# A change to a kernel

A Trainium2 kernel in raw Bass. Each change is traced through the code before it is run; then its result is given, and at the end why.

## The inputs

From the reference program:

~~~python
D_MODEL = 1024
BATCH = 1
SEQ = 2048
DEPTH = 1
DEC_BATCH = 8
DEC_SEQ = 16
PAST_LEN = 1024
CHUNK = 64
HEAD_DIM = 64
N_HEADS_A = 8
N_HEADS_B = 8
WIDTH_A = N_HEADS_A * HEAD_DIM
WIDTH_B = N_HEADS_B * HEAD_DIM
MIX_WIDTH = WIDTH_A + WIDTH_B
Q_BLOCK = 128
LEFT_CHUNKS = 8
LEFT_REACH = LEFT_CHUNKS * CHUNK
BAND = LEFT_REACH + CHUNK
REL_CLIP = 128
D_FF = -(-(8 * D_MODEL) // (3 * 256)) * 256
D_IN = 3 * WIDTH_A + N_HEADS_A + 3 * WIDTH_B
EPS = 1e-6
SCALE = HEAD_DIM ** -0.5
kernel_name = "hymba_fox_chunkband_stream_encoder"
_drawn_inputs = setup_inputs
def setup_inputs(seed: int = 0) -> dict:
    key = jax.random.key(seed)
    ks = jax.random.split(key, 20)
    nrm = jax.random.normal
    f32 = jnp.float32
    b_len = min(LEFT_REACH, PAST_LEN)
    gain = lambda k, n: 1.0 + 0.05 * nrm(k, (DEPTH, n), f32)
    return {
        "x_prompt": nrm(ks[0], (BATCH, SEQ, D_MODEL), f32),
        "x_sample": nrm(ks[1], (DEC_BATCH, DEC_SEQ, D_MODEL), f32),
        "cache_a_k": nrm(ks[2], (DEPTH, DEC_BATCH, PAST_LEN, N_HEADS_A, HEAD_DIM), f32),
        "cache_a_v": nrm(ks[3], (DEPTH, DEC_BATCH, PAST_LEN, N_HEADS_A, HEAD_DIM), f32),
        "cache_a_logf": jax.nn.log_sigmoid(4.0 + nrm(ks[4], (DEPTH, DEC_BATCH, PAST_LEN, N_HEADS_A), f32)),
        "cache_b_k": nrm(ks[5], (DEPTH, DEC_BATCH, b_len, N_HEADS_B, HEAD_DIM), f32),
        "cache_b_v": nrm(ks[6], (DEPTH, DEC_BATCH, b_len, N_HEADS_B, HEAD_DIM), f32),
        "norm_mix_pre": gain(ks[7], D_MODEL),
        "w_in": nrm(ks[8], (DEPTH, D_MODEL, D_IN), f32) * D_MODEL ** -0.5,
        "b_forget": 4.0 + 0.5 * nrm(ks[9], (DEPTH, N_HEADS_A), f32),
        "rel_bias": 0.1 * nrm(ks[10], (DEPTH, N_HEADS_B, 2 * REL_CLIP + 1), f32),
        "gain_out_a": gain(ks[11], WIDTH_A),
        "gain_out_b": gain(ks[12], WIDTH_B),
        "w_out": nrm(ks[13], (DEPTH, MIX_WIDTH, D_MODEL), f32) * MIX_WIDTH ** -0.5,
        "norm_mix_post": gain(ks[14], D_MODEL),
        "norm_ffn_pre": gain(ks[15], D_MODEL),
        "w_gate": nrm(ks[16], (DEPTH, D_MODEL, D_FF), f32) * D_MODEL ** -0.5,
        "w_up": nrm(ks[17], (DEPTH, D_MODEL, D_FF), f32) * D_MODEL ** -0.5,
        "w_down": nrm(ks[18], (DEPTH, D_FF, D_MODEL), f32) * D_FF ** -0.5,
        "norm_ffn_post": gain(ks[19], D_MODEL),
    }
def setup_inputs(seed=0):
    import zlib
    import numpy as np
    out = dict(_drawn_inputs(seed))
    spreads = {}
    factors = {}
    for name, (base, spread) in spreads.items():
        noise = np.random.default_rng([zlib.crc32(name.encode()), seed]).standard_normal(out[name].shape)
        drawn = base * np.exp(spread * noise) if base else spread * noise
        out[name] = __import__('jax').numpy.asarray(drawn.astype(out[name].dtype))
    for name, factor in factors.items():
        out[name] = (out[name] * factor).astype(out[name].dtype)
    return out
~~~

## The kernel

This version passes the check below. Parts that the changes do not touch are left out, as marked.

~~~python
import concourse.bass as bass
from concourse import mybir
from collections import namedtuple
from contextlib import ExitStack
F32 = mybir.dt.float32
F32R = mybir.dt.float32r
ALU = mybir.AluOpType
ACT = mybir.ActivationFunctionType
AX = mybir.AxisListType
ds = bass.ds
P = 128
D = 1024
KD = D // P
SEQ = 2048
NB, NQ = 8, 16
PAST_A, PAST_B = 1024, 512
TOK = SEQ + NB * NQ
NT = TOK // P
H, HD = 8, 64
GW = H * HD
FF = 2816
NJ = FF // P
# ... lines 23 to 27 left out
def f32(ap):
    return ap.bitcast(F32)
class Mem:
    def __init__(self, nc, ctx, tag, keep):
        self.nc, self.ctx, self.tag, self.keep, self.sems = nc, ctx, tag, keep, []
    def sb(self, name, shape, dt=F32):
        return self.ctx.enter_context(self.nc.sbuf_tensor(f"{self.tag}_{name}", shape, dt))
    def ps(self, name, shape):
        return self.ctx.enter_context(self.nc.psum_tensor(f"{self.tag}_{name}", shape, F32))
    def sem(self, name):
        s = self.keep.enter_context(self.nc.semaphore(f"{self.tag}_{name}"))
        self.sems.append(s)
        return s
# ... lines 41 to 58 left out
def front(nc, t, keep, neg_c):
# ... lines 60 to 81 left out
    with ExitStack() as ctx:
# ... lines 83 to 134 left out
        with nc.Block() as block:
            @block.sync
            def _(sp):
                def load_x(c):
                    if c >= NT:
                        return
                    if c >= NX:
                        sp.wait_ge(s_xl, c - NX + 1)
                        sp.wait_ge(s_sq, c - NX + 1)
                    sp.dma_start(xr[c % NX], t["xT"][:, :, c * P:(c + 1) * P]).then_inc(s_xr[c % NX], 16)
# ... lines 145 to 310 left out
            def _(act):
# ... lines 312 to 332 left out
                def evict(q, c):
# ... lines 334 to 338 left out
                    nc.scalar.activation(vo[n % 2][:], pv[n % 2][:, 0:CW], ACT.Copy, scale=rcol[:, c:c + 1]).then_inc(s_ve, 1)
                    if q == 0:
                        nc.scalar.activation(fcol[:, c, :], pv[n % 2][:, CW:WX], ACT.Copy, scale=rcol[:, c:c + 1]).then_inc(s_fe, 1)
                def lf_out(r):
# ... lines 343 to 348 left out
                    nc.scalar.activation(lfc[:, :w], pz[r][0:H, :w], ACT.Copy).then_inc(s_lc, 1)
                    if r < NR - 1:
                        if r >= 1:
                            act.wait_ge(s_scan, r)
                        nc.scalar.activation(nlf[:, :w], pz[r][0:H, :w], ACT.Copy, scale=-1.0).then_inc(s_nl, 1)
# ... lines 354 to 380 left out
            def _(dve):
# ... lines 382 to 431 left out
                def caches():
# ... lines 433 to 437 left out
                    nc.vector.tensor_scalar(css, css, -1.0, None, ALU.mult).then_inc(s_css, 1)
                def z_out(q, i):
# ... lines 440 to 445 left out
                    nc.vector.tensor_tensor(zo[n % NZO][:, :w], pz[b][:, :w], rb[:, t0:t0 + w], ALU.mult).then_inc(s_ze, 1)
# ... lines 447 to 459 left out
                def diagonal(c):
# ... lines 461 to 465 left out
                    nc.vector.tensor_scalar(red[c % 2][:], eye[:], rcol[:, c:c + 1], None, ALU.mult).then_inc(s_dg, 1)
                dve.wait_ge(s_rel, 16)
                nc.vector.tensor_copy(ext[:, 0:P - 1], rel[:, 2 * CLIP:].to_broadcast([H, P - 1])).then_inc(s_ext, 1)
                nc.vector.tensor_copy(ext[:, P - 1:], rel[:, ::-1]).then_inc(s_ext, 1)
                near = PAST_B + NQ - 1 - CLIP
                nc.vector.tensor_copy(ext2[:, 0:near], rel[:, 2 * CLIP:].to_broadcast([H, near])).then_inc(s_ext, 1)
# ... lines 472 to 482 left out
                dve.wait_ge(s_skew, 16 * (P // 16))
                for q in range(NV, NS):
                    for i in range(2 * NBK):
# ... lines 486 to 491 stand in the diff
NKA, NKB = PAST_A // P, PAST_B // P
def all_jobs():
    out = [("fox", p, i) for p in range(NPAIR // 2) for i in range(QB)]
    band = [("band", p, i) for p in range(NPAIR // 2, NPAIR) for i in range(QB)]
    every = len(band) // NST
    for x, job in enumerate(band):
# ... lines 498 to 501 left out
JOBS = all_jobs()
NJOB = len(JOBS)
PAIR_AT = [JOBS.index(("fox" if p < NPAIR // 2 else "band", p, 0)) for p in range(NPAIR)]
# ... lines 505 to 509 left out
def job_tiles(n):
    kind, p, i = JOBS[n]
    if kind == "stream":
        return list(range(stream_keys(p) + 1))
    return list(range(max(0, i - 4) if kind == "band" else 0, i + 1))
# ... lines 515 to 541 left out
def value_order(order):
# ... lines 543 to 547 left out
            out[n, g] = held[:k]
            held = held[k:] + [(n, g)]
    out["rest"] = held
# ... lines 551 to 557 stand in the diff
    M0 = counted(min(len(job_groups(n)[-1]), 2) for n in range(NJOB) if JOBS[n][0] == "fox")
    ORDER = attend_order()
    VALUES = value_order(ORDER)
# ... lines 561 to 565 left out
    WIDE = PAIR_AT[NPAIR // 2]
# ... lines 567 to 576 left out
        return LONGS[n][0], LONGS[n][1 if len(LONGS[n]) > 1 else 0]
    with ExitStack() as ctx:
        m = Mem(nc, ctx, "att", keep)
# ... lines 580 to 587 stand in the diff
        bb = [m.sb(f"bb{u}", [P, 2, SEQ]) for u in range(2)]
        sx = [m.sb(f"sx{u}", [P, 2, SEQ]) for u in range(NSX)]
        pts = [m.sb(f"pts{u}", [P, 2, 4, P]) for u in range(NPT)]
        ot = m.sb("ot", [P, P])
# ... lines 592 to 604 left out
        S = [[m.ps(f"s{e}{u}", [P, 512]) for u in range(2)] for e in range(2)]
# ... lines 606 to 609 left out
        bt = [sx[u][:, 1, 5 * P:5 * P + LMAX] for u in (1, 0)]
        qr = [sx[u][:, 0, LMAX:LMAX + GW].rearrange("p (c t) -> p c t", c=CH) for u in (1, 0)]
        kn = [sx[2][:, 0, LMAX:LMAX + GW].rearrange("p (c t) -> p c t", c=CH),
# ... lines 613 to 618 stand in the diff
        s_v = [m.sem(f"v{u}") for u in range(2)]
        s_b = [m.sem(f"bias{u}") for u in range(2)]
        s_b0 = m.sem("bias_first")
        s_v0 = m.sem("v_first")
        s_os = [m.sem(f"o_stored{u}") for u in range(NOS)]
        (s_pool, s_mk, s_hi, s_lo, s_sc, s_bi, s_ex, s_tr, s_ca, s_cd, s_pv, s_ot, s_to, s_rc, s_ev, s_es, s_st, s_rd, s_far, s_near, s_brel) = (
            m.sem(n) for n in (
                "pool_consts", "masked_bias", "split_high", "split_low", "scores", "biased", "exp", "turned", "copied_act",
                "copied_dve", "pv", "stream_o", "stream_turned", "recips", "evicted", "stream_evicted", "sums_turned", "recips_stored", "far_in", "near_in", "tables"))
# ... lines 628 to 634 left out
        def fox(p):
            return p < NPAIR // 2
        def rows(p):
            return (0, 128 * p) if fox(p) else (2 * GW, 128 * (p - NPAIR // 2))
        def splits_at(n):
            kind, p, i = JOBS[n]
            return [8 * (p + 1) + i - 4] if kind != "stream" and p + 1 < NPAIR and 4 <= i < 12 else []
# ... lines 642 to 665 left out
        with nc.Block() as block:
            @block.sync
            def _(sp):
                def load_raw(x):
                    p, c = x // 8, CHUNKS[x % 8]
                    base, off = rows(p)
# ... lines 672 to 677 left out
                def load_v(p):
                    u = p % 2
                    if p >= 2:
                        sp.wait_ge(s_pv, T0[PAIR_AT[p - 1]])
                    sp.dma_start(vv[u][:], t["v"][0:SEQ, p * P:(p + 1) * P].rearrange("(a p) c -> p a c", p=P)).then_inc(s_v[u], 16)
                def load_bias(p):
                    u = p % 2
                    if p >= 2:
                        sp.wait_ge(s_bi, 2 * S0[PAIR_AT[p - 1]])
                    for e in range(2):
                        sp.dma_start(bb[u][:, e, :], neg_c[2 * p + e:2 * p + e + 1, :].to_broadcast([P, SEQ])).then_inc(s_b[u], 16)
                def store(n):
                    kind, p, i = JOBS[n]
                    evicted(sp, n)
                    if kind == "stream":
                        band, b = divmod(p, NB)
# ... lines 694 to 697 left out
                def load_queries(band):
                    r0 = band * 2 * GW
                    sp.wait_ge(s_tr, T0[WIDE - 2 + 2 * band])
                    sp.dma_start(qr[band], t["zT"][r0:r0 + GW, SEQ:].rearrange("(c p) t -> p c t", p=P)).then_inc(l_q[band], 16)
                    sp.wait_ge(s_tr, T0[WIDE - 1 + band])
                    sp.dma_start(kn[band], t["zT"][r0 + GW:r0 + 2 * GW, SEQ:].rearrange("(c p) t -> p c t", p=P)).then_inc(l_q[band], 16)
                def load_keys(s):
                    band, b = divmod(s, NB)
                    keys = t["cache_bk"] if band else t["cache_ak"]
                    for h in range(stream_keys(s) // 4):
                        x = HALVES.index((s, h))
                        if x < 2:
                            sp.wait_ge(s_bi, 2 * S0[WIDE])
                        else:
                            ps, ph = HALVES[x - 2]
                            sp.wait_ge(s_sc, S0[STREAM_AT[ps]] + ph + 1)
                        sp.dma_start(kr[x % 2], keys[b][:, :, h * 512:(h + 1) * 512]).then_inc(l_k[x % 2], 16)
                def load_table(s):
                    band, b = divmod(s, NB)
                    if band == 0:
                        if s >= 2:
                            sp.wait_ge(s_bi, 2 * S0[STREAM_AT[s - 2] + 1])
                        else:
                            sp.wait_ge(s_tr, T0[WIDE - 2 + 2 * s])
                        sp.dma_start(bt[s % 2], t["csum"][b * H:(b + 1) * H, None, :].to_broadcast([H, NQ, LMAX])).then_inc(l_b[s % 2], 16)
                    elif b == 0:
                        sp.wait_ge(s_bi, 2 * S0[STREAM_AT[s - 2] + 1])
# ... lines 725 to 730 left out
                def load_values(s):
                    band, b = divmod(s, NB)
                    vals = t["cache_bv"] if band else t["cache_av"]
                    for h in range(stream_keys(s) // 4):
                        x = HALVES.index((s, h))
                        if x < 2:
                            sp.wait_ge(s_bi, 2 * S0[WIDE])
# ... lines 738 to 744 left out
                    sp.dma_start(vnew[0:NQ], t["v"][SEQ + b * NQ:SEQ + (b + 1) * NQ, band * GW:(band + 1) * GW]).then_inc(l_n, 16)
                def load_first(c0, c1, b_sem, v_sem):
                    for e in range(2):
                        sp.dma_start(bb[0][:, e, c0:c1], neg_c[e:e + 1, c0:c1].to_broadcast([P, c1 - c0])).then_inc(b_sem, 16)
# ... lines 749 to 758 left out
                sp.dma_start(far[:], bass.AP(rbd.tensor, rbd.offset + 2 * CLIP, [[0, P], [2 * CLIP + 1, H]]),
                             allow_slow_non_contiguous=True).then_inc(s_far, 16)
                for h in range(H):
                    walk = bass.AP(sk.tensor, sk.offset + h * P * 3 * P + P - 1, [[3 * P - 1, P], [1, 2 * P]])
                    sp.dma_start(brel[:, h, 3 * P:5 * P], walk).then_inc(s_near, 16)
                for n in range(NJOB):
                    kind, p, i = JOBS[n]
                    if kind != "stream" and p + 1 < NPAIR:
# ... lines 767 to 780 left out
                    if n - 1 in STREAM_AT and JOBS[n - 1][1] + 1 < NST:
                        load_values(JOBS[n - 1][1] + 1)
                        if JOBS[n - 1][1] + 2 < NST:
# ... lines 784 to 789 stand in the diff
                sp.wait_ge(s_rc, 1)
                sp.dma_start(recips.rearrange("(u p) q -> p u q", p=P), inverse).then_inc(s_rd, 16)
                for u in range(NOS):
# ... lines 793 to 795 left out
            def _(pool):
# ... lines 797 to 799 left out
                nc.gpsimd.affine_select(out=mask[:], in_=mask[:], compare_op=ALU.is_ge, fill=NEG, base=0,
                                        pattern=[[-1, P]], channel_multiplier=1).then_inc(s_pool, 1)
                nc.gpsimd.affine_select(out=eye[:], in_=eye[:], compare_op=ALU.not_equal, fill=1.0, base=0,
                                        pattern=[[-1, P]], channel_multiplier=1).then_inc(s_pool, 1)
                pool.wait_ge(s_pool, 4)
                def masked(n):
                    kind, p, i = JOBS[n]
# ... lines 807 to 817 left out
                    if 4 <= i < 12:
                        pool.wait_ge(s_bi, 2 * S0[n - 2])
                    if n == 12:
                        pool.wait_ge(s_dc, 1)
                    if i > 12:
                        pool.wait_ge(s_bi, 2 * S0[n])
                    nc.gpsimd.tensor_tensor(out[:, :, w - P:], bb[u][:, :, i * P:(i + 1) * P],
                                            mask[:, None, :].to_broadcast([P, 2, P]), ALU.add).then_inc(s_mk, 1)
# ... lines 826 to 843 left out
                def band_table():
                    pool.wait_ge(s_far, 16)
                    nc.gpsimd.tensor_copy(brel[:, :, 0:3 * P], far[:, :, None].to_broadcast([P, H, 3 * P])).then_inc(s_brel, 1)
# ... lines 847 to 852 left out
                def split(x):
# ... lines 854 to 859 left out
                    if p >= 2:
                        pool.wait_ge(s_sc, S0[PAIR_AT[p - 1]])
                    if c >= 4:
                        nc.gpsimd.tensor_scalar(part[:], part[:], SCALE, None, ALU.mult).then_inc(s_psc, 1)
# ... lines 864 to 885 left out
            def _(pe):
                def stream_score(n, g):
                    s = JOBS[n][1]
                    band, b = divmod(s, NB)
                    k = S0[n] + g
                    c0, w = pieces(s)[g]
                    if g == 0:
                        pe.wait_ge(s_qb, s + 1)
                        pe.wait_ge(l_q[band], 32)
# ... lines 895 to 903 left out
                    last.then_inc(s_sc, 1)
                def score(n, g):
                    kind, p, i = JOBS[n]
# ... lines 907 to 926 left out
                    last.then_inc(s_sc, 1)
# ... lines 928 to 976 left out
                def values(n, g):
                    kind, p, i = JOBS[n]
# ... lines 979 to 1030 left out
            def _(act):
# ... lines 1032 to 1040 left out
                def exps(n, e):
# ... lines 1042 to 1049 left out
                    kind, p, i = JOBS[n]
# ... lines 1051 to 1056 left out
                    nc.scalar.activation(sx[n % NSX][:, e, :w], sx[n % NSX][:, e, :w], ACT.Exp, bias=nm[n % NSX][:, e:e + 1],
                                         scale=-1.0, accum_out=total).then_inc(s_ex, 1)
# ... lines 1059 to 1084 left out
            def _(dve):
# ... lines 1086 to 1119 left out
                def block_queries(s):
                    band, b = divmod(s, NB)
                    if s % NB == 0:
                        dve.wait_ge(l_q[band], 32)
                    if s >= 2:
                        dve.wait_ge(s_sc, S0[STREAM_AT[s - 2] + 1])
# ... lines 1126 to 1130 left out
                def stream_biased(n, g):
# ... lines 1132 to 1134 left out
                    dve.wait_ge(s_sc, k + 1)
# ... lines 1136 to 1147 left out
                def biased(n, g):
                    kind, p, i = JOBS[n]
# ... lines 1150 to 1158 left out
                    dve.wait_ge(s_sc, k + 1)
# ... lines 1160 to 1194 left out
                def stream_outward(n):
# ... lines 1196 to 1201 left out
                    nc.vector.scalar_tensor_tensor(ot[:], po[n % 2][:, 0:P], rc[:], mine[:], ALU.mult, ALU.mult).then_inc(s_ot, 1)
# ... lines 1203 to 1210 left out
                def invert_sums():
                    dve.wait_ge(s_st, 1)
                    dve.wait_ge(s_plo, 8 * (NPAIR - 1))
# ... lines 1214 to 1242 left out
                invert_sums()
                for x in ended:
                    evict(x)
# ... lines 1246 to 1251 stand in the diff
        w = max(w for _, w in TWIN)
        first = ctx.enter_context(nc.sbuf_tensor("ahead_first", [P, KD * 2 * w], F32))
        second = ctx.enter_context(nc.sbuf_tensor("ahead_second", [P, 2 * KD * P], F32))
        self.hidden = first[:].rearrange("p (k t) -> p k t", k=KD)
        self.weights = second[:].rearrange("p (a k c) -> p a k c", a=2, k=KD)
        self.act = first[:, 0:NJ * P].rearrange("p (j t) -> p j t", j=NJ)
        self.down = [first[:, NJ * P + 512 * u:NJ * P + 512 * (u + 1)] for u in range(4)]
        self.down += [second[:, 512 * u:512 * (u + 1)] for u in range(4)]
        self.resid = [second[:, u * D:(u + 1) * D] for u in range(2)]
def mix_sems(m):
    NW = 4
    l_w = [m.sem(f"w{u}") for u in range(NW)]
    l_o = [m.sem(f"o{u}") for u in range(3)]
    l_r = [m.sem(f"recips{u}") for u in range(2)]
    l_x = [m.sem(f"x{u}") for u in range(3)]
    s_ahead = m.sem("ahead")
    s_gains = m.sem("gains_late")
    st1 = [m.sem(f"x1_stored{u}") for u in range(3)]
    sth = [m.sem(f"h_stored{u}") for u in range(2)]
    (s_g, s_wh, s_wl, s_c, s_on, s_sq, s_q1, s_q2, s_st, s_var, s_r, s_oh, s_ol, s_y, s_ta, s_yb, s_s1, s_v1, s_r1, s_y1, s_x1,
# ... lines 1272 to 1274 left out
    return (l_w, l_o, l_r, l_x, s_ahead, s_gains, st1, sth, s_g, s_wh, s_wl, s_c, s_on, s_sq, s_q1, s_q2, s_st, s_var, s_r, s_oh, s_ol,
            s_y, s_ta, s_yb, s_s1, s_v1, s_r1, s_y1, s_x1, s_s2, s_v2, s_r2, s_h, s_th, s_ht)
class Arena:
    def __init__(self, nc, ctx, tag, size):
        self.nc, self.tag = nc, tag
        self.base = -(-nc.sbuf_base // 32) * 32
        ctx.enter_context(nc.sbuf_tensor(f"{tag}_arena", [P, size // 4], F32))
    def at(self, name, shape, dt, offset):
        return self.nc.alloc_sbuf_tensor_at(f"{self.tag}_{name}", shape, dt, offset=self.base + offset)
XB = 4 * (KD // 2) * max(w for _, w in TWIN)
AT_WH, AT_WL, AT_SUMS = (0, 28672), (10240, 38912), 20480
AT_V, AT_RAW, AT_SR, AT_X = 49152, 57344, 65536, 83008
AT_P = AT_X + 14 * XB
# ... lines 1288 to 1294 stand in the diff
    def at(name, shape, dt, offset):
        return nc.alloc_sbuf_tensor_at(f"mix_{name}", shape, dt, offset=base + offset)
    def row(name, offset):
        return at(name, [P, D], F32, offset)
# ... lines 1299 to 1302 left out
    wh = at("wh", [P, KD, D], F32R, AT_X)
    wl = at("wl", [P, KD, D], F32R, AT_X + 32768)
# ... lines 1305 to 1312 left out
    x1 = [row(f"x1{u}", (AT_RAW + 4096, AT_WL[1] + 2048, AT_P + 384)[u]) for u in range(3)]
    y = [row(f"y{u}", (AT_WH[1] + 4096, AT_WH[0] + 4096)[u]) for u in range(2)]
    xr = [row(f"xr{u}", (AT_V, AT_WH[1], AT_SUMS + 4096)[u]) for u in range(3)]
# ... lines 1316 to 1322 stand in the diff
    s1, r1, s2, r2 = ([tiny(f"{n}{u}", 1) for u in range(2)] for n in ("s1", "r1", "s2", "r2"))
    (X0, X1), (Y0, Y1), (Z0, Z1), (W0, W1) = bank
    py = [[X0, Y0], [Z0, W0]]
    ph = [X1, Y1]
    pq = Z1
    (l_w, l_o, l_r, l_x, s_ahead, s_gains, st1, sth, s_g, s_wh, s_wl, s_c, s_on, s_sq, s_q1, s_q2, s_st, s_var, s_r, s_oh, s_ol,
     s_y, s_ta, s_yb, s_s1, s_v1, s_r1, s_y1, s_x1, s_s2, s_v2, s_r2, s_h, s_th, s_ht) = sems
# ... lines 1330 to 1333 left out
    def sync(sp):
        def load_o(x):
            if x >= 3:
                sp.wait_ge(s_ol, x - 2)
                sp.wait_ge(s_sq, x - 2)
            sp.dma_start(o[x % 3][:], mixed(t)[x]).then_inc(l_o[x % 3], 16)
        def load_recips(x):
            if x * P >= SEQ:
                return
            if x >= 2:
                sp.wait_ge(s_on, x - 1)
            for e in range(2):
                rows = recips[(2 * x + e) * KD:(2 * x + e + 1) * KD, :]
                sp.dma_start(rs[x % 2][64 * e:64 * e + 64], rows[None].to_broadcast([64, KD, P])).then_inc(l_r[x % 2], 16)
        def load_x(x):
            if x >= 3:
                sp.wait_ge(s_x1, x - 2)
            sp.dma_start(xr[x % 3][:], t["x"][x * P:(x + 1) * P, :]).then_inc(l_x[x % 3], 16)
        def load_ahead():
# ... lines 1353 to 1355 left out
                sp.wait_ge(sth[u], 16 * len(range(u, tiles, 2)))
            sp.dma_start(ahead.weights, t["w_gu"][0]).then_inc(s_ahead, 16)
            for c in range(0, KD, KD // 2):
# ... lines 1359 to 1374 stand in the diff
            sp.wait_ge(s_x1, x + 1)
            sp.dma_start(t["x1"][x * P:(x + 1) * P, :], x1[x % 3][:]).then_inc(st1[x % 3], 16)
        def store_h(x):
            sp.wait_ge(s_ht, x + 1)
            sp.dma_start(t["hT"][:, :, x * P:(x + 1) * P], ht[x % 2][:]).then_inc(sth[x % 2], 16)
        for x in range(NT):
            if real(x + 1):
                load_x(x + 1)
            if real(x + 3):
                load_o(x + 3)
                load_recips(x + 3)
# ... lines 1386 to 1392 left out
    def scalar(act):
        def high(x):
# ... lines 1395 to 1397 left out
            nc.scalar.activation(oh[x % 2][:], o[x % 3][:], ACT.Copy).then_inc(s_oh, 1)
# ... lines 1399 to 1403 left out
        def group_a(x, c):
# ... lines 1405 to 1408 left out
            nc.scalar.activation(ta[c][:], py[c][0][:], ACT.Copy, scale=r[x % 2][:, 0:1]).then_inc(s_ta, 1)
# ... lines 1410 to 1415 left out
        def second_sum(x):
# ... lines 1417 to 1420 left out
            nc.scalar.activation(h[x % 2][:], x1[x % 3][:], ACT.Square, accum_out=s2[x % 2][:]).then_inc(s_s2, 1)
        def hidden(x):
# ... lines 1423 to 1425 left out
            nc.scalar.activation(h[x % 2][:], x1[x % 3][:], ACT.Copy, scale=r2[x % 2][:, 0:1]).then_inc(s_h, 1)
        for e in range(2):
            rows = recips[e * KD:(e + 1) * KD, :]
            act.dma_start(rs[0][64 * e:64 * e + 64], rows[None].to_broadcast([64, KD, P])).then_inc(l_r[0], 16)
# ... lines 1430 to 1436 stand in the diff
                squares(0)
        for x in range(NT - 1):
            high(x + 1)
# ... lines 1440 to 1448 left out
    def gpsimd(pool):
# ... lines 1450 to 1453 left out
        nc.gpsimd.affine_select(out=eye[:], in_=eye[:], compare_op=ALU.not_equal, fill=1.0, base=0,
                                pattern=[[-1, P]], channel_multiplier=1).then_inc(s_c, 1)
        pool.wait_ge(s_c, 4)
        def scaled(x):
# ... lines 1458 to 1464 left out
            nc.gpsimd.tensor_tensor(o[x % 3][:], o[x % 3][:], rs[x % 2][:], ALU.mult).then_inc(s_on, 1)
# ... lines 1466 to 1473 left out
        for sem in later:
# ... lines 1475 to 1494 left out
    def tensor(pe):
# ... lines 1496 to 1509 left out
        def product(x, c, g):
# ... lines 1511 to 1514 left out
            for k in range(g * HK, (g + 1) * HK):
                if x == 0 and c == 0:
                    pe.wait_ge(s_wl, k + 1)
# ... lines 1518 to 1536 left out
    def vector(dve):
# ... lines 1538 to 1547 left out
        def variance(x):
# ... lines 1549 to 1552 left out
            nc.vector.tensor_scalar(ss[x % 2][:], pq[:, c0:c0 + 4].rearrange("p (g n) -> p g n", g=2)[:, :, 0], 1.0 / GW, EPS,
                                    ALU.mult, ALU.add).then_inc(s_var, 1)
        def group_b(x, c):
# ... lines 1556 to 1559 left out
            nc.vector.scalar_tensor_tensor(y[x % 2][:, c * HALF:(c + 1) * HALF], py[c][1][:], r[x % 2][:, 1:2], ta[c][:],
                                           ALU.mult, ALU.add).then_inc(s_yb, 1)
        def hidden(x):
# ... lines 1563 to 1565 left out
            for c in range(2):
                last = nc.vector.tensor_tensor(ht[x % 2][:, 4 * c:4 * c + 4, :],
                                               ph[c][:].rearrange("p (k t) -> p k t", k=4),
                                               g_ffn[:, 4 * c:4 * c + 4, None].to_broadcast([P, 4, P]), ALU.mult)
            last.then_inc(s_ht, 1)
        def resid(x):
            dve.wait_ge(s_s1, x + 1)
            nc.vector.tensor_scalar(s1[x % 2][:], s1[x % 2][:], 1.0 / D, EPS, ALU.mult, ALU.add).then_inc(s_v1, 1)
        def resid_add(x):
            dve.wait_ge(s_r1, x + 1)
            nc.vector.scalar_tensor_tensor(y[x % 2][:], y[x % 2][:], r1[x % 2][:, 0:1], g_post[:], ALU.mult, ALU.mult).then_inc(s_y1, 1)
# ... lines 1577 to 1581 left out
            nc.vector.tensor_tensor(x1[x % 3][:], y[x % 2][:], xr[x % 3][:], ALU.add).then_inc(s_x1, 1)
        def second(x):
            dve.wait_ge(s_s2, x + 1)
            nc.vector.tensor_scalar(s2[x % 2][:], s2[x % 2][:], 1.0 / D, EPS, ALU.mult, ALU.add).then_inc(s_v2, 1)
# ... lines 1586 to 1592 stand in the diff
        group_sum(0)
        dve.wait_ge(s_gains, 32)
        for x in range(NT - 1):
            if real(x - 1):
                group_b(x - 1, 1)
            variance(x)
# ... lines 1599 to 1610 left out
def up_sems(m):
    st = [m.sem(f"a_stored{u}") for u in range(2)]
    l_w = [m.sem(f"weights{u}") for u in range(2)]
    h0, ht, h3, h6, l0, lt, l3, l6 = (m.sem(f"w_{a}_{b}") for a in ("high", "low") for b in ("first", "sums", "lower", "up"))
# ... lines 1615 to 1617 left out
    return (st, l_w, h0, ht, h3, h6, l0, lt, l3, l6, l_h, s_t, s_sp, s_sd, s_hh, s_hl, s_pr, s_p1, s_add, s_g1, s_g2, s_a), m.sems
def down_sems(m, st_y):
    l_d = [m.sem(f"down_weights{u}") for u in range(8)]
    s_first = m.sem("first_high")
    s_low = m.sem("a_low_pool")
    l_x = [m.sem(f"x1{u}") for u in range(2)]
    (l_a, s_g, s_wh, s_wl, s_used, s_ah, s_al, s_y, s_ev, s_ss, s_vv, s_rr, s_sc, s_out, s_pw) = (m.sem(n) for n in (
# ... lines 1625 to 1631 stand in the diff
    NX = 7
    HALF = 512
    NM = 2 * NT
    NPY = 4
    LATE_W = 16
    act_t = nc.dram_tensor("mid_act", (P, NJ, TOK), F32, kind="Internal").ap()
    with ExitStack() as ctx:
        m = Mem(nc, ctx, "ffn", None)
        arena = Arena(nc, ctx, "ffn", FFN_BYTES)
        at = arena.at
        wr = [ahead.weights, at("wr1", [P, 2, KD, P], F32, AT_RAW)[:]]
        tr = at("tr", [P, 4, HK, P], F32, AT_SUMS)
        wh = [at(f"wh{u}", [P, 5, HK, P], F32R, AT_WH[u]) for u in range(2)]
        wl = [at(f"wl{u}", [P, 5, HK, P], F32R, AT_WL[u]) for u in range(2)]
        vh = at("vh", [P, 2, HK, P], F32R, AT_V)
        vl = at("vl", [P, 2, HK, P], F32R, AT_V + 4096)
        hr = ahead.hidden
        sr = at("sr", [P, 3, HK, WM], F32, AT_SR)
        hh = [at(f"hh{x}", [P, HK, WM], F32R, AT_X + 2 * XB * x) for x in range(NX)]
        hl = [at(f"hl{x}", [P, HK, WM], F32R, AT_X + 2 * XB * x + XB) for x in range(NX)]
        p1, u2, u3, c22, c21, c12, sg = (at(name, [P, WM], F32, AT_P + 1472 * k) for k, name in enumerate((
            "p1", "u2", "u3", "c22", "c21", "c12", "sg")))
# ... lines 1654 to 1660 stand in the diff
            if j < 4:
                return AT_SR + 4096 * j
            if j < 7:
                return (AT_SUMS + 2048, AT_RAW, AT_RAW + 4096)[j - 4]
            return AT_X + 4096 * (j - 7)
        dr = ahead.down
        NW = len(dr)
        dh = [at(f"dh{j}", [P, HALF], F32R, down_at(j)) for j in range(NJ)]
        dl = [at(f"dl{j}", [P, HALF], F32R, down_at(j) + 2048) for j in range(NJ)]
        ar = ahead.act
# ... lines 1671 to 1674 left out
        x1 = ahead.resid
        g_post = [at("g_post0", [P, HALF], F32, AT_SUMS + 6144), at("g_post1", [P, HALF], F32, AT_V + 6144)]
# ... lines 1677 to 1681 left out
        py = [b[0] for b in bank]
        def slot(q):
            return q if q < 4 else (q - 4) % NW
        def landed(q):
            return 16 if q < 4 else 16 * ((q - 4) // NW + 1 + (slot(q) < 4))
# ... lines 1687 to 1702 left out
        with nc.Block() as block:
            @block.sync
            def _(sp):
                def weights(n):
# ... lines 1707 to 1713 left out
                    sp.dma_start(wr[n % 2], t["w_gu"][n % NJ]).then_inc(l_w[n % 2], 16)
# ... lines 1715 to 1724 left out
                def down_weights(q):
                    if q >= 2 * NJ:
                        return
                    c, j = divmod(q, NJ)
                    if 4 <= q < 8:
                        sp.wait_ge(s_wl, q - 3)
                    if q >= 12:
                        sp.wait_ge(s_wl, q - NW + 1)
                    sp.dma_start(dr[slot(q)], t["w_dn"][j][:, c * HALF:(c + 1) * HALF]).then_inc(l_d[slot(q)], 16)
# ... lines 1734 to 1743 left out
                def resid(i):
                    if i >= 2:
                        sp.wait_ge(st_y[i % 2], 16 * (i // 2))
                    sp.dma_start(x1[i % 2], t["x1"][i * P:(i + 1) * P, :]).then_inc(l_x[i % 2], 16)
                store_x1, store_h = mix.sync(sp)
                store_x1(NT - 2)
                store_h(NT - 3)
                sp.wait_ge(mix.s_yb, 2 * NT)
                sp.wait_ge(mix.st1[0], 16 * len(range(0, NT, 3)))
# ... lines 1753 to 1756 left out
                for n in range(NU):
                    p, j = divmod(n, NJ)
                    weights(n + 2)
                    if n == NU - 8:
# ... lines 1761 to 1764 left out
                        for q in range(4):
                            down_weights(q)
                    if n == NU - 2:
                        for q in range(4, 8):
                            down_weights(q)
                        for sem in (l6, l3, l0):
                            sp.wait_ge(sem, NU - 1)
                        sp.wait_ge(s_t, 4 * (NU - 1))
                        for q in range(8, 12):
                            down_weights(q)
                    if n == NU - 1:
                        for q in range(12, 18):
                            down_weights(q)
                        acts(1)
                        for q in range(18, NJ):
                            down_weights(q)
                    if j == 2 and p + 1 < len(TWIN):
                        for u in range(2):
                            sp.wait_ge(mix.sth[u], 16 * len(range(u, NT, 2)))
                        hidden(p + 1)
                    store(n)
                up_done(sp)
                for c in range(2):
                    sp.dma_start(g_post[c][:], t["g_fpost"][:, c * HALF:(c + 1) * HALF].to_broadcast([P, HALF])).then_inc(s_g, 16)
                for q in range(NJ, NJ + NW):
                    down_weights(q)
                for u in range(2):
                    sp.wait_ge(st[u], 16 * (NU // 2))
                for n in range(NM):
                    c, i = divmod(n, NT)
                    acts(n + 2)
                    if n == NT - 1:
                        for q in range(NJ + NW, 2 * NJ):
                            down_weights(q)
                        sp.wait_ge(s_wl, 2 * NJ)
                        for u in range(3):
                            sp.wait_ge(mix.st1[u], 16 * len(range(u, NT, 3)))
                        resid(0)
                    if c == 1:
                        if i + 1 < NT:
                            resid(i + 1)
                        if i < NT - 1:
                            sp.wait_ge(s_sc, 2 * i + 2)
                            sp.dma_start(t["y"][i * P:(i + 1) * P, :], x1[i % 2]).then_inc(st_y[i % 2], 16)
                            continue
                        for x in range(2):
                            cs = slice(x * HALF, (x + 1) * HALF)
                            sp.wait_ge(s_sc, 2 * i + 1 + x)
                            sp.dma_start(t["y"][i * P:(i + 1) * P, cs], x1[i % 2][:, cs]).then_inc(st_y[i % 2], 16)
# ... lines 1814 to 1816 left out
            def _(pool):
# ... lines 1818 to 1848 left out
                pool.wait_ge(mix.s_x1, NT - 2)
                pool.wait_ge(mix.s_ahead, 48)
# ... lines 1851 to 1876 left out
            def _(pe):
# ... lines 1878 to 1915 left out
                for n in range(NU):
                    for x in range(NX):
                        if n == 0:
                            if x < 5 and x != 3:
                                pe.wait_ge((mix.s_ta, mix.s_yb, mix.s_ta, None, mix.s_yb)[x], 2 * NT - (x < 2))
                            if x == 4:
                                turn_h(NT - 1)
                        if n == 1 and x == 0:
                            pe.wait_ge(mix.s_ht, NT)
# ... lines 1925 to 2109 left out
            def _(dve):
# ... lines 2111 to 2160 left out
                def add_rows(i):
# ... lines 2162 to 2165 left out
                    nc.vector.scalar_tensor_tensor(x1[u][:, 0:HALF], ys[:, i, :], rr[:, i:i + 1], x1[u][:, 0:HALF], ALU.mult,
                                                   ALU.add).then_inc(s_sc, 1)
                    dve.wait_ge(s_ev, n + 1)
                    nc.vector.scalar_tensor_tensor(x1[u][:, HALF:], yo[u][:], rr[:, i:i + 1], x1[u][:, HALF:], ALU.mult,
                                                   ALU.add).then_inc(s_sc, 1)
# ... lines 2171 to 2174 left out
                dve.wait_ge(mix.s_sq, NT)
                dve.wait_ge(mix.s_on, NT)
                dve.wait_ge(mix.s_ahead, 48)
# ... lines 2178 to 2197 left out
                dve.wait_ge(mix.st1[2], 16 * len(range(2, NT, 3)))
                dve.wait_ge(mix.s_h, NT - 2)
                dve.wait_ge(mix.s_th, NT - 1)
                dve.wait_ge(mix.sth[1], 16 * len(range(1, NT, 2)))
                for n in range(NU):
# ... lines 2203 to 2235 left out
                    if n == 0:
# ... lines 2237 to 2240 left out
                        dve.wait_ge(mix.st1[1], 16 * len(range(1, NT, 3)))
                        dve.wait_ge(mix.s_th, NT)
# ... lines 2243 to 2273 left out
                    if n == 0:
                        dve.wait_ge(mix.sth[0], 16 * len(range(0, NT, 2)))
                    if n >= 2:
                        dve.wait_ge(st[u], 16 * (n // 2))
                    nc.vector.tensor_tensor(ao[u][:, 0:w], sg[:, :w], c12[:, :w], ALU.mult).then_inc(s_a, 1)
                    dve.wait_ge(s_g2, n + 1)
                    nc.vector.tensor_tensor(ao[u][:, w:2 * w], c21[:, :w], c22[:, :w], ALU.mult).then_inc(s_a, 1)
# ... lines 2281 to 2302 left out
def encoder(nc, t):
    neg_c = nc.dram_tensor("mid_neg_c", (H, SEQ), F32, kind="Internal").ap()
    recips = nc.dram_tensor("mid_recips", (2 * H * QB, P), F32, kind="Internal").ap()
    with ExitStack() as late:
        fresh = Mem(nc, None, "mix", late)
        mix = mix_sems(fresh)
# ... lines 2309 to 2318 stand in the diff
def kernel(**inputs):
    import numpy as np
    import concourse.bacc as bacc
# ... lines 2322 to 2324 left out
    x = np.concatenate([a["x_prompt"].reshape(-1, D), a["x_sample"].reshape(-1, D)])
# ... lines 2326 to 2335 left out
    data = {
# ... lines 2337 to 2348 left out
        "g_mix": feature_column(np.concatenate([a["gain_out_a"][0], a["gain_out_b"][0]])),
        "g_ffn": feature_column(a["norm_ffn_pre"][0]),
# ... lines 2351 to 2367 left out
    keep = min(PAST_B, SEQ)
# ... lines 2369 to 2373 left out
~~~

## The check

Each version is built for the chip and then run in the instruction-level simulator with its race detector on. The run must end, and the outputs must be finite and agree with the reference within bounds. A version can fail by a data race, a semaphore race, a deadlock, NaN or inf, wrong values, a read of memory that it has not written, or a refusal by the build. The simulator fills memory that was never written with NaN and refuses most reads of bytes that still belong to an earlier tile.

## Change 1, to the kernel above

~~~diff
--- before.py
+++ after.py
@@ -486,6 +486,7 @@
                         z_out(q, i)
                         if i == 3:
                             low(q + 1)
+WSKIP = 176
 QB = SEQ // P
 NPAIR = 2 * H // 2
 NST = 2 * NB
@@ -551,7 +552,7 @@
     return out
 def turn_list(order):
     return [(n, g) for what, n, g in order if what == "turn"]
-def attend(nc, t, keep, neg_c, recips):
+def attend(nc, t, keep, neg_c, recips, l_wout):
     T0 = counted(len(job_groups(n)) for n in range(NJOB))
     S0 = counted(score_count(n) for n in range(NJOB))
     E0 = counted(1 if is_stream(n) else 2 for n in range(NJOB))
@@ -580,8 +581,11 @@
         brel = m.sb("brel", [P, H, 5 * P])
         far = m.sb("far", [P, H])
         raw = [m.sb(f"raw{u}", [P, 512]) for u in range(NRAW)]
+        at_kh = nc.sbuf_base
         kh = [m.sb(f"kh{u}", [P, SEQ], F32R) for u in range(2)]
+        at_kl = nc.sbuf_base
         kl = [m.sb(f"kl{u}", [P, SEQ], F32R) for u in range(2)]
+        at_qh = nc.sbuf_base
         qh = [m.sb(f"qh{u}", [P, SEQ], F32R) for u in range(2)]
         ql = [m.sb(f"ql{u}", [P, SEQ], F32R) for u in range(2)]
         vv = [m.sb(f"vv{u}", [P, QB, P]) for u in range(2)]
@@ -613,6 +617,8 @@
               sx[2][:, 1, 5 * P + GW:5 * P + 2 * GW].rearrange("p (c t) -> p c t", c=CH)]
         vnew = sx[2][:, 1, 5 * P:5 * P + GW]
         qb = [sx[2][:, 1, 5 * P + 2 * GW + P * u:5 * P + 2 * GW + P * (u + 1)].rearrange("p (c q) -> p c q", c=CH) for u in range(2)]
+        w_at = [at_kh + 4 * WSKIP, at_kl + 4 * WSKIP, at_qh, at_qh + 4 * D]
+        w_first = [nc.alloc_sbuf_tensor_at(f"att_w_first{k}", [P, D], F32, offset=w_at[k]) for k in range(4)]
         own = mb[:, 0, 0:GW]
         inverse = raw[0][:, 0:2 * P].rearrange("p (u q) -> p u q", u=2)
         s_raw = [m.sem(f"raw{u}") for u in range(NRAW)]
@@ -784,6 +790,9 @@
                             load_table(JOBS[n - 1][1] + 2)
                     if n >= 1:
                         store(n - 1)
+                    if kind == "band" and p == NPAIR - 1 and 4 <= i < 8:
+                        sp.wait_ge(s_sc, S0[PAIR_AT[NPAIR - 1]])
+                        sp.dma_start(w_first[i - 4][:], t["w_out"][i - 4]).then_inc(l_wout[i - 4], 16)
                     if kind != "stream" and p + 1 < NPAIR and 2 <= i < 10:
                         load_raw(8 * (p + 1) + i - 2)
                 store(NJOB - 1)
@@ -1246,6 +1255,7 @@
                 for x in VALUES["rest"]:
                     if last_of(*x):
                         evict(x[0])
+    return w_first
 TWIN = [(0, 362), (724, 362), (1448, 364)]
 class Ahead:
     def __init__(self, nc, ctx):
@@ -1288,7 +1298,7 @@
 AT_AO = AT_P + 7 * 1472
 FFN_BYTES = AT_AO + 16 * max(w for _, w in TWIN)
 MixStage = namedtuple("MixStage", "sync scalar gpsimd tensor vector s_ahead s_on s_sq s_st s_y s_ta s_yb s_var s_x1 s_h s_th s_ht st1 sth")
-def mix_out(nc, t, sems, later, ahead, recips, base, bank):
+def mix_out(nc, t, sems, later, ahead, recips, base, bank, w_first):
     HALF = 512
     NW = 4
     HK = KD // 2
@@ -1316,7 +1326,7 @@
     h = [row(f"h{u}", (AT_WL[1] + 6144, AT_P + 4480)[u]) for u in range(2)]
     ht = [at(f"ht{u}", [P, KD, P], F32, (AT_AO, AT_V + 4096)[u]) for u in range(2)]
     g_post = row("g_post", AT_WH[1] + 8192)
-    wr = [x1[0], x1[1], x1[2], y[0]]
+    wr = w_first + [x1[0], x1[1], x1[2], y[0]]
     eye = at("eye", [P, P], F32, AT_AO + 4096)
     g_mix, g_ffn, ones, power = tiny("g_mix", KD), tiny("g_ffn", KD), tiny("ones", 2), tiny("power", 2)
     ss, r = ([tiny(f"{n}{u}", 2) for u in range(2)] for n in ("ss", "r"))
@@ -1359,16 +1369,14 @@
                 sp.dma_start(ahead.hidden[:, c:c + KD // 2, :2 * w], t["hT"][:, c:c + KD // 2, t0:t0 + 2 * w]).then_inc(s_ahead, 16)
         load_o(0)
         sp.dma_start(g_mix[:], t["g_mix"]).then_inc(s_g, 16)
-        for k in range(KD):
-            if k >= NW:
-                sp.wait_ge(s_wl, k - NW + 1)
-            sp.dma_start(wr[k % NW][:], t["w_out"][k]).then_inc(l_w[k % NW], 16)
-            if k == 3:
-                load_o(1)
-                load_recips(1)
-                load_x(0)
-                sp.dma_start(g_ffn[:], t["g_ffn"]).then_inc(s_gains, 16)
-                sp.dma_start(g_post[:], t["g_post"].to_broadcast([P, D])).then_inc(s_gains, 16)
+        for k in range(NW, KD):
+            sp.dma_start(wr[k][:], t["w_out"][k]).then_inc(l_w[k % NW], 16)
+        load_o(1)
+        load_recips(1)
+        sp.wait_ge(s_wl, NW)
+        load_x(0)
+        sp.dma_start(g_ffn[:], t["g_ffn"]).then_inc(s_gains, 16)
+        sp.dma_start(g_post[:], t["g_post"].to_broadcast([P, D])).then_inc(s_gains, 16)
         load_o(2)
         load_recips(2)
         def store_x1(x):
@@ -1430,7 +1438,7 @@
         act.wait_ge(s_g, 16)
         for k in range(KD):
             act.wait_ge(l_w[k % NW], 16 * (k // NW + 1))
-            nc.scalar.activation(wh[:, k, :], wr[k % NW][:], ACT.Copy, scale=g_mix[:, k:k + 1]).then_inc(s_wh, 1)
+            nc.scalar.activation(wh[:, k, :], wr[k][:], ACT.Copy, scale=g_mix[:, k:k + 1]).then_inc(s_wh, 1)
             if k == 3:
                 high(0)
             if k == 5:
@@ -1586,7 +1594,7 @@
         dve.wait_ge(s_g, 16)
         for k in range(KD):
             dve.wait_ge(s_wh, k + 1)
-            nc.vector.scalar_tensor_tensor(wl[:, k, :], wr[k % NW][:], g_mix[:, k:k + 1], f32(wh[:, k, :]), ALU.mult,
+            nc.vector.scalar_tensor_tensor(wl[:, k, :], wr[k][:], g_mix[:, k:k + 1], f32(wh[:, k, :]), ALU.mult,
                                            ALU.subtract).then_inc(s_wl, 1)
             if k == 3:
                 low(0)
@@ -1625,7 +1633,7 @@
         "act_in", "gain", "down_high", "down_low", "down_used", "a_high", "a_low", "down_products", "evicted", "squares", "var", "rms",
         "scaled", "out", "power"))
     return (l_d, s_first, s_low, l_x, st_y, l_a, s_g, s_wh, s_wl, s_used, s_ah, s_al, s_y, s_ev, s_ss, s_vv, s_rr, s_sc, s_out, s_pw), m.sems
-def output_and_ffn(nc, t, mix_sem, up, down, ahead, recips):
+def output_and_ffn(nc, t, mix_sem, up, down, ahead, recips, w_first):
     HK = KD // 2
     WM = max(w for _, w in TWIN)
     NU = len(TWIN) * NJ
@@ -1654,7 +1662,7 @@
         ao = [at(f"ao{u}", [P, 2 * WM], F32, AT_AO + 8 * WM * u) for u in range(2)]
         bank = [[m.ps(f"{b}{u}", [P, 512]) for u in range(2)] for b in "xyzw"]
         X, Y, Z, W = bank
-        mix = mix_out(nc, t, mix_sem, up[-1] + down[-1], ahead, recips, arena.base, bank)
+        mix = mix_out(nc, t, mix_sem, up[-1] + down[-1], ahead, recips, arena.base, bank, w_first)
         (st, l_w, h0, ht, h3, h6, l0, lt, l3, l6, l_h, s_t, s_sp, s_sd, s_hh, s_hl, s_pr, s_p1, s_add, s_g1, s_g2, s_a) = up[0]
         (l_d, s_first, s_low, l_x, st_y, l_a, s_g, s_wh, s_wl, s_used, s_ah, s_al, s_y, s_ev, s_ss, s_vv, s_rr, s_sc, s_out, s_pw) = down[0]
         def down_at(j):
@@ -2309,10 +2317,10 @@
         st_y = [fresh.sem(f"y_stored{u}") for u in range(2)]
         with ExitStack() as keep:
             front(nc, t, keep, neg_c)
-            attend(nc, t, keep, neg_c, recips)
+            w_first = attend(nc, t, keep, neg_c, recips, mix[0])
         up, down = up_sems(Mem(nc, None, "up", late)), down_sems(Mem(nc, None, "down", late), st_y)
         ahead = Ahead(nc, late)
-        output_and_ffn(nc, t, mix, up, down, ahead, recips)
+        output_and_ffn(nc, t, mix, up, down, ahead, recips, w_first)
 _SCRATCH = {"fT": (H, TOK), "csum": (NB * H, PAST_A + NQ), "skew": (H, P, 3 * P), "skew2": (H, NQ, PAST_B + 2 * NQ),
             "mixT": (D, TOK), "x1": (TOK, D), "hT": (P, KD, TOK)}
 _OUTPUTS = {"y": (TOK, D), "zT": (4 * GW, TOK), "v": (TOK, 2 * GW), "lfT": (H, TOK)}
~~~

### Trace

1. Hunks, in order.
 - `WSKIP = 176`; `attend` takes `l_wout` (`mix[0]`, the four `l_w` semaphores).
 - `at_kh`, `at_kl`, `at_qh` record `nc.sbuf_base` between allocations.
 - `w_at`/`w_first`: four [P, D] F32 views over `kh[0]`, `kl[0]` and `qh[0]`.
 - Band jobs of pair 7, i = 4..7: a wait on `s_sc`, then a DMA of `t["w_out"][i - 4]`, adding 16 to `l_wout[i - 4]`.
 - `attend` returns `w_first`; `mix_out` and `output_and_ffn` take it.
 - `wr` becomes eight entries: `w_first + [x1[0], x1[1], x1[2], y[0]]`.
 - The sync loop loads only k = 4..7, and its `s_wl` waits go. One `sp.wait_ge(s_wl, NW)` stands before `load_x(0)` and the gains.
 - The ScalarE and VectorE reads become `wr[k]`.

2. Sizes and legality. Each `kh`, `kl`, `qh` slot is 2048·4 = 8192 bytes. `w_first[0]` takes bytes 704..4800 of `kh[0]`, `w_first[1]` the same of `kl[0]`, and `w_first[2]`, `w_first[3]` take 0..4096 and 4096..8192 of `qh[0]`. All lie inside slot 0, 4-byte aligned. No space is added. The new DMA goes DRAM to SBUF, fp32 to fp32, issued from SP, which is legal.

3. Can the early load overwrite operands still in use? Pair 7 has p % 2 = 1 by the slot convention seen in `load_v` and `load_bias`; pair 6 has slot 0. `sp.wait_ge(s_sc, S0[PAIR_AT[NPAIR - 1]])` waits for every score before pair 7's first job. Those scores are the readers of slot 0 of `kh`, `kl`, `qh`. In the job loop `load_raw` runs only under `p + 1 < NPAIR`, so no split for a pair 8 rewrites the slot. The definition of `kr` is left out; its first use waits on `s_bi` at `2 * S0[WIDE]`, a bias count, which points at no `kh` byte. Nothing printed conflicts.

4. Can that wait stall? At job (band, 7, 4), SP waits for scores of jobs before (band, 7, 0). Their loads were issued in earlier trips, and `store(n - 1)` already required later work. It closes without a cycle.

5. Do the names reach the reader? `mix[0]` is `l_w`, first in the tuple from `mix_sems`, kept in `late`, so it outlives `keep`. The list at `for sem in later` is `up[-1] + down[-1]`, without `l_w`. The value from `attend` therefore survives into the next block.

6. Semaphore counts on `l_w[0]`. Increment 1: the `attend` DMA of k = 0, +16. Increment 2: the mix DMA of k = 4, `.then_inc(l_w[k % NW], 16)`, +16. ScalarE waits `16 * (k // NW + 1)`: 16 at k = 0, 32 at k = 4. The same holds for k = 1/5, 2/6 and 3/7. Totals match.

7. Is increment 1 complete before DMA 2 can increment? Before the change, `if k >= NW: sp.wait_ge(s_wl, k - NW + 1)` stood before the second load. `s_wl` follows `s_wh`, which follows ScalarE's wait for 16, so the first load had landed. That wait is removed for k = 4..7. The new `sp.wait_ge(s_wl, NW)` comes after all four loads. In `attend`, no printed line waits on `l_wout`; the tail shows waits for stores (`for u in range(NOS)`), with lines 793 to 795 left out and unchanged, so they cannot name the new argument.

8. Does issue order on SP rescue it? The Trainium skill's DMA page says that a DMA's 16 increments come from up to 16 engines finishing independently, that completion is not FIFO per issuing engine, and that with two DMAs in flight on one semaphore a wait can pass before the earlier one has fully landed. So `act.wait_ge(l_w[0], 16)` at k = 0 can be met by increments of the k = 4 load, with `w_first[0]` incomplete. Between the two DMAs lie the rest of pair 7 and a block change, so in time the first is probably done. No printed line makes it ordered. Several other reused DMA semaphores here are guarded by a consumer wait (`load_v` on `s_pv`, `load_o` on `s_ol`, `down_weights` on `s_wl`). This suspicion stands, for all four semaphores.

9. Do the new loads hit unread `w_first` bytes? Take B as the base at entry to `attend`. `brel` is 8·640·4 = 20480 bytes and `far` 32, then `raw` at 2048·NRAW, so `qh[0]` starts at B + 20512 + 2048·NRAW + 32768. In the next stage `ahead_first` is 8·2·364·4 = 23296 and `ahead_second` 8192, so the arena starts at B + 31488 (if B is 32-aligned). Relative to the arena, `w_first[2]` and `w_first[3]` cover 21792 + 2048·NRAW for 8192 bytes. `y[0]` is `AT_WH[1] + 4096` = 32768..36864; `x1[1]` is `AT_WL[1] + 2048` = 40960..45056.

10. NRAW is left out. NRAW 2 gives 25888..34080 and NRAW 5 gives 32032..40224, both crossing `y[0]`; NRAW 8 gives 38176..46368, crossing `x1[1]`. For 2 through 11 one of `wr[5]`, `wr[7]` is crossed. Those loads are issued with no wait for ScalarE's or VectorE's reads of `wr[2]`, `wr[3]`. A data race is therefore likely, subject to the hidden constant.

11. The gains and `load_x(0)`. `g_post` at 36864..40960 may cross `w_first[3]`, but `sp.wait_ge(s_wl, NW)` means VectorE finished k = 3, and `s_wl` at k implies `s_wh` at k. It closes. `load_x(1)` comes later on SP, after that wait.

12. Does the wait on `s_wl` deadlock? VectorE's k = 0..3 need `s_g` and `s_wh`; ScalarE needs `s_g` and `l_w`, plus `high(0)` after k = 3, whose `load_o(0)` is issued earlier. `load_o(1)` and `load_recips(1)` also precede the wait. No cycle appears.

13. Weighing. The semaphore fault holds for every NRAW and is met at ScalarE's first `l_w` wait, k = 0. The byte overlap needs the hidden constant and bites at k = 2 or 3. The forecast is a semaphore race: two loads on one `l_w` with nothing ordering the first's completion before the second. A data race is the next candidate.

Verdict before the run: it fails with a semaphore race (chance of passing: 20 in 100).

### Result

The version failed with a data race.

~~~text
RaceCondition: Single-core race (core 0)
READ(att_w_first3_5692) without proper synchronization with prior op WRITE(mix_y0_20931) that updates mix_w3 to 32, but this READ only waited on mix_w3 >= 16. The prior op is SDMA packets on HWDGE queue of SP (qSPDynamicHW) engines 0,1,2,3,4,5,6,7,8,9,10,11,12,13,14,15 (#538 on engine 0).
Prior Instruction I-21020 :  SP DMACopy out=[dt.float32@mix_y0_20931_set:[[1024, 128], [1, 1024]]] in=[dt.float32@in_w_out_set+917504:[[1024, 128], [1, 1024]]] queue=qSPDynamicHW mode=Copy oob_is_err=True cce_op=AluOpType.bypass single_packet=False ant_dge_precooked=True  update:S[mix_w3]+=16
Current Instruction I-32779 : ACT Activation wait:S[mix_w3]>=16 out=[dt.float32r@mix_wh_20911_set+3072:[[8192, 128], [1, 1024]]] in=[dt.float32@att_w_first3_5692_set:[[1024, 128], [1, 1024]], 0, dt.float32@mix_g_mix_20942_set+3:[[8, 128], [1, 1]], 0] func=ActivationFunctionType.Copy  update:S[mix_w_high]++1
~~~

## Trying a fix

Step 10 found it: `mix_y0` is `wr[7]` (source offset 917504), loaded over `att_w_first3` before ScalarE's k = 3 read, which waits only for `mix_w3` >= 16. Restoring the removed `s_wl` wait per load also closes the semaphore fault of step 8.

~~~diff
--- before.py
+++ after.py
@@ -1371,4 +1371,5 @@
         sp.dma_start(g_mix[:], t["g_mix"]).then_inc(s_g, 16)
         for k in range(NW, KD):
+            sp.wait_ge(s_wl, k - NW + 1)
             sp.dma_start(wr[k][:], t["w_out"][k]).then_inc(l_w[k % NW], 16)
         load_o(1)
~~~

The load of k = 7 now waits for `s_wl` >= 4, so both engines have read `w_first[3]` and its predecessors. Loads 4 to 6 follow the consumption of the first load on their semaphore, and counts stay 16 and 32. VectorE's first four steps need none of the waiting loads, so no cycle appears. The remaining risk is a left-out tile, such as `oh[0]` or `o[0]`, that crosses `w_first` bytes before VectorE's read. Chance of passing: 76 in 100.

The patched version passed the check.

The run bears out the `s_wl` wait as a cure: the k = 7 load now follows the reads of `w_first[3]`. The shared-count half was never reported, so the "semaphore fault of step 8" that the try says it closes stays unproven; the patched version was not run on a chip. The early loads in `attend` remain, but loads 4 to 7 again wait one by one, giving up that overlap. Of loads 4 to 7, only k = 7 itself crosses an early view. The later `sp.wait_ge(s_wl, NW)` is now redundant.

## Why change 1 failed

The deciding rule, from the message: a DMA may not overwrite bytes that an earlier row's reader has still to read, and a wait that counts only that earlier row's load orders nothing against the later one. Before the change, `sp.wait_ge(s_wl, k - NW + 1)` held the k = 7 load until VectorE had finished k = 3. A larger wait at k = 3 would only have ordered the loss. A chip could be harmed: the code lets row block 7 overwrite part of block 3 before it is read.

The trace in hindsight. Step 13 went wrong. Steps 9 and 10 had found, with correct sums, that `y[0]` may cross the bytes of `w_first[2]` and `w_first[3]`, but step 13 ranked "a semaphore race" first because it "holds for every NRAW". It assumed that the checker would raise the shared `l_w` at k = 0.

Step 10's own range, NRAW 2 through 11, made a byte overlap very likely before the run, and no printed wait stood between load and read. The data race should have led.

Step 8's shared-count hazard has support in the Trainium skill's DMA page, but the run reached ScalarE's k = 3 read without reporting it at k = 0, 1 or 2, where `l_w` is shared in the same way. Steps 7 and 8 looked only for a wait that names `l_wout`. The same page says that an engine's semaphore increment lands only after every earlier write from that engine, so a full-count wait on a later DMA of the same SP queue over the same engines, such as a store at the end of `attend`, also orders the early loads before the mix loads. The lines that would show such a wait are left out, so step 8's "can be met by increments of the k = 4 load" and step 13's "holds for every NRAW" were not established. In the patched version the second load on each `l_w` is issued only after VectorE has finished with the first one's row, so its increments come after the wait that counted the first.

To carry over. When a load is moved ahead into another stage's buffer and the waits on later loads are removed, compute both stages' byte ranges from one base and check every later load against each early view. A load that crosses an early view needs an order after that view's last read. A shared count is a fault only if the later increments are ordered neither after the wait nor after the increments that it counted, so look for waits on other semaphores in between before ranking it first.
